# A change to a kernel

A Trainium2 kernel in raw Bass. Each change is traced through the code before it is run; then its result is given, and at the end why.

## The inputs

From the reference program:

~~~python
D_MODEL = 1024
BATCH = 1
SEQ = 256
DEPTH = 1
N_Q_HEADS = 16
N_KV_HEADS = 2
HEAD_DIM = 64
Q_PER_KV = N_Q_HEADS // N_KV_HEADS
WINDOW = 128
BLOCK = 128
ROPE_THETA = 500000.0
ROPE_DIM = HEAD_DIM // 4
ATTN_W = N_Q_HEADS * HEAD_DIM
KV_W = N_KV_HEADS * HEAD_DIM
CONV_CH = D_MODEL
CONV_WIDTH = 31
D_FF = 2816
PLE_DIM = 256
EPS = 1e-6
NEG_INF = -1e30
SPLIT_SIZES = (ATTN_W, KV_W, KV_W, 2 * CONV_CH, 2 * D_MODEL)
D_IN = sum(SPLIT_SIZES)
N_MOD = 9
GLA_HEADS = 4
GLA_DK = D_MODEL // 2
GLA_DV = D_MODEL
GLA_HK = GLA_DK // GLA_HEADS
GLA_HV = GLA_DV // GLA_HEADS
GLA_RANK = 16
GLA_TAU = 16.0
GLA_CHUNK = 64
FOX_HEADS = 16
FOX_HD = D_MODEL // FOX_HEADS
FOX_W = FOX_HEADS * FOX_HD
Q_BLOCK = 128
SPLITS = (GLA_DK, GLA_DK, GLA_DV, GLA_RANK, GLA_DV, FOX_W, FOX_W, FOX_W, FOX_HEADS, D_MODEL, D_MODEL)
IN_COLS = 2 * GLA_DK + 2 * GLA_DV + GLA_RANK + 3 * FOX_W + FOX_HEADS + 2 * D_MODEL
_drawn_inputs = setup_inputs
def setup_inputs(seed=0):
    out = dict(first_inputs(seed))
    for name, value in second_inputs(seed + 1).items():
        if name != "x":
            out[name + "_2"] = value
    return out
def setup_inputs(seed=0):
    import zlib
    import numpy as np
    out = dict(_drawn_inputs(seed))
    spreads = {}
    factors = {'mix_norm': 2.753,
     'q_norm': 8.0,
     'k_norm': 8.0,
     'sinks': 32.934,
     'dw_b': 4.133,
     'conv_ln_g': 3.019,
     'conv_ln_b': 8.0,
     'ffn2_norm': 3.12,
     'ple_gate_norm': 42.515,
     'g_post_2': 12.546,
     'b_a_2': 6.257,
     'b_f_2': 64.0,
     'g_gla_2': 29.6,
     'ple_norm': 6.191,
     'w_pb_2': 4.959}
    for name, (base, spread) in spreads.items():
        noise = np.random.default_rng([zlib.crc32(name.encode()), seed]).standard_normal(out[name].shape)
        drawn = base * np.exp(spread * noise) if base else spread * noise
        out[name] = __import__('jax').numpy.asarray(drawn.astype(out[name].dtype))
    for name, factor in factors.items():
        out[name] = (out[name] * factor).astype(out[name].dtype)
    return out
~~~

## The kernel

This version passes the check below. Parts that the changes do not touch are left out, as marked.

~~~python
from contextlib import ExitStack
import concourse.bass as bass
from concourse import mybir
F32 = mybir.dt.float32
F32R = mybir.dt.float32r
BF16 = mybir.dt.bfloat16
I32 = mybir.dt.int32
ALU = mybir.AluOpType
ACT = mybir.ActivationFunctionType
AX = mybir.AxisListType.X
P = 128
S = 256
T = S // P
D = 1024
KC = D // P
FF = 2816
FC = FF // P
HALF = 256
UPB = FF // HALF
UNIT = 1024
RING = 8
# ... lines 22 to 26 left out
HD = 64
GH = 4
# ... lines 29 to 96 left out
def two_blocks(nc, A, consts, out):
    ctx = ExitStack()
    with ctx:
        at = [nc.sbuf_base + 31 & ~31]
        def place(name, shape, dt=F32, base=None):
            size = 1
            for n in shape[1:]:
                size *= n
            size *= 2 if dt == BF16 else 4
            if base is None:
                base = at[0]
                at[0] += size + 31 & ~31
            return nc.alloc_sbuf_tensor_at(name, shape, dt, offset=base), base, base + (size + 31 & ~31)
        def keep(name, shape, dt=F32):
            return place(name, shape, dt)[0]
        raw, RAW0, e = place("raw", [P, RING, UNIT])
        w_lo, _, _ = place("w_lo", [P, RING, UNIT], F32R, RAW0)
        w_hi = keep("w_hi", [P, RING, UNIT], F32R)
        x = keep("x", [P, T, D])
        a_hi = keep("a_hi", [P, KC, S], F32R)
        a_lo = keep("a_lo", [P, KC, S], F32R)
        b_hi, B0, _ = place("b_hi", [P, KC, S], F32R)
        b_lo = keep("b_lo", [P, KC, S], F32R)
        m_hi, _, _ = place("m_hi", [P, D], F32R, B0)
        m_lo, _, _ = place("m_lo", [P, D], F32R, B0 + 8192)
        GT, GT0, _ = place("GT", [P, 3, D])
# ... lines 123 to 125 left out
        maskD = keep("maskD", [P, P], BF16)
        par = keep("par", [P, KC, NROW])
        csil = keep("csil", [P, KC])
        gain0 = keep("gain0", [P, KC])
        modA = keep("modA", [P, 3, KC])
        modB = keep("modB", [P, 3, KC])
        gq, GQ0, _ = place("gq", [P, HD])
        scaled_ident, _, _ = place("scaled_ident", [P, P], F32, GQ0)
        gk = keep("gk", [P, HD])
        sinkb = keep("sinkb", [P, NH])
# ... lines 136 to 145 stand in the diff
        nsink = keep("nsink", [P, NH])
        epsb = keep("epsb", [P, 3])
        half_ss = keep("half_ss", [P, 2])
        first_half = keep("first_half", [P, 4])
        root_bias = keep("root_bias", [P, 4])
        kd, KD0, _ = place("kd", [P, GH * S])
        shift, _, _ = place("shift", [P, KC, P], F32, KD0)
        junk, _, _ = place("junk", [P, D], F32, B0 + 12288)
        ys, _, _ = place("ys", [P, 2, 512], F32, KD0)
        ys_lo, _, _ = place("ys_lo", [P, 2, 512], F32R, KD0)
        at[0] += (RAW0 - at[0]) % 256
        ARENA2 = at[0]
        ada, ADA0, _ = place("ada", [P, 3, D])
        acc_m, ACC0, _ = place("acc_m", [P, 2, D])
        brow, BROW0, _ = place("brow", [1, D])
        ft, _, e = place("ft", [P, T, NFT], F32, GT0 + 4 * D)
        ft_lo, _, _ = place("ft_lo", [P, T, NFT], F32R, GT0 + 4 * D)
        ft_hi, _, e = place("ft_hi", [P, T, NFT], F32R, e)
        fw, _, e = place("fw", [96, NFT], F32, e)
        fws, _, e = place("fws", [96, NFT], F32R, e)
        assert e <= GT0 + 12 * D
        spec, _, _ = place("spec", [P, 2, 3, 512], F32, ADA0)
        fi, _, e = place("fi", [P, 3, S], F32, ACC0)
        fi_lo, _, _ = place("fi_lo", [P, 3, S], F32R, ACC0)
        fi_hi, _, e = place("fi_hi", [P, 3, S], F32R, e)
        ytmp, _, e = place("ytmp", [P, 512], F32, e)
        assert e <= BROW0
        ysq, _, _ = place("ysq", [P, 2, 512], F32, ACC0)
        y3, _, _ = place("y3", [M3 + 1, 2, 512], F32, BROW0)
        y3_lo, _, _ = place("y3_lo", [M3 + 1, 2, 512], F32R, BROW0)
        ARENA = at[0] + (RAW0 - at[0]) % 256
        hid_hi, _, e = place("hid_hi", [P, FC, S], F32R, ARENA)
        hid_raw, HR0, _ = place("hid_raw", [P, FC * S], F32, e)
        hid_lo, _, e = place("hid_lo", [P, FC, S], F32R, HR0)
        HB = e
        h, _, _ = place("h", [P, T, D], F32, HB)
        sg, _, e = place("sg", [P, 2, T, HALF], F32, HB)
        hid, _, e = place("hid", [P, 2, T, P], F32, e)
        turned_even, _, END = place("turned_even", [P, 4, 2, P], F32, e)
        turned_odd, _, _ = place("turned_odd", [P, 4, 2, P], F32, KD0)
        assert END <= nc.sbuf_usable_end, (END, nc.sbuf_usable_end)
        prow, _, e = place("prow", [NROW, D], F32, ARENA)
        grow8, _, _ = place("grow8", [KC, P], F32, e)
        csg, _, e = place("csg", [P, 2, T, HALF], F32, ARENA)
        cub, _, e = place("cub", [P, 2, T, HALF], F32, e)
# ... lines 191 to 197 left out
        wraw, _, v = place("wraw", [96, D], F32, U1)
        wst, _, v = place("wst", [96, D], F32R, v)
        assert v <= e
        qkv, Q0, e = place("qkv", [P, T, 1280], F32, e)
        gates, _, e = place("gates", [P, T, 2 * D], F32, e)
        lns, _, e = place("lns", [P, 16], F32, e)
        assert e <= END, (e, END)
        qT, _, _ = place("qT", [P, KC, S], F32, ARENA)
        cf, _, _ = place("cf", [P, KC, S], F32, ARENA)
        qsq, _, e = place("qsq", [P, T, 18, HD], F32, B0)
        rope, _, e = place("rope", [P, T, 4, 18, 8], F32, e)
        assert e <= GT0
        pr, _, e = place("pr", [P, 2, 512], F32, B0)
        pt, _, e = place("pt", [P, 2, 512], F32, e)
        kTz, _, e = place("kTz", [P, 2, 2, S], F32, e)
        kdup, _, e = place("kdup", [P, T, 2, 2, HD], F32, e)
        qs, _, e = place("qs", [P, T, NH], F32, e)
        nqs, _, e = place("nqs", [P, T, NH], F32, e)
        assert e <= GT0
        emb, _, e = place("emb", [P, T, D], F32, ARENA)
        grow, _, _ = place("grow", [P, D], F32, B0 + 4096)
        pin, _, _ = place("pin", [P, T, 256], F32, B0 + 12288)
        va, _, e = place("va", [P, T, D], F32, ARENA2)
        ra, _, e = place("ra", [P, T, D], F32, e)
        gates2, _, _ = place("gates2", [P, T, 2 * D], F32, ARENA2)
        qa, QA0, e = place("qa", [P, GH, S], F32, e)
        ka, _, e = place("ka", [P, GH, S], F32, e)
        ggla, _, e = place("ggla", [P, D], F32, e)
        bc, _, e = place("bc", [P, GH, S], F32, e)
        AT, _, e = place("AT", [P, 3, GH, P], F32, e)
        qb, _, e = place("qb", [AUG, NH, S], F32, e)
        kb, _, e = place("kb", [AUG, NH, S], F32, e)
        vb, _, e = place("vb", [P, T, D], F32, e)
        ga_ss, _, e = place("ga_ss", [P, 5, 8], F32, e)
        assert e <= nc.sbuf_usable_end
        glam, _, _ = place("glam", [P, NGLA, P], F32, GT0)
        zt, _, _ = place("zt", [P, T, 512], F32, B0)
        ya, _, e = place("ya", [P, GH, S], F32, B0 + 4096)
        la, _, e = place("la", [P, GH, S], F32, e)
        assert e <= GT0
        dd, _, e = place("dd", [P, 2, 512], F32, B0)
        gtmp, _, e = place("gtmp", [P, 512], F32, e)
        qk, _, e = place("qk", [P, GH * S], F32, e)
        lf, _, e = place("lf", [P, 3, T, NH], F32, B0 + 12288)
        Frow, _, e = place("Frow", [NH, 2, S], F32, e)
        smT, _, e = place("smT", [32, S], F32, e)
        assert e <= GT0
        pr2, _, e = place("pr2", [P, 2, 512], F32, QA0)
        pt2, _, e = place("pt2", [P, 2, 512], F32, e)
        oat, _, e = place("oat", [P, T, D], F32, e)
        ps = ctx.enter_context(nc.psum_tensor("ps", [P, 8, 512], F32))
        def acc(t, s):
            return ps[:, 2 * t + s, :]
# ... lines 251 to 261 left out
        def behind(t):
            return ps[:, 4 + 2 * t:6 + 2 * t, :].rearrange("p b n -> p (b n)")
# ... lines 264 to 267 left out
        def sem(name):
            if name not in sems:
                sems[name] = ctx.enter_context(nc.semaphore(name))
            return sems[name]
# ... lines 272 to 292 left out
        def ffn_units(wgu, wdn):
            up = [cols_units(wgu, j * HALF, 2 * HALF, FF + j * HALF) for j in range(UPB)]
            return up[0], row_units(wdn)
        ffn = [None] * 4
        ffn[0] = ffn_units(A["ffn1_wgu"][0], A["ffn1_wdown"][0])
# ... lines 298 to 310 left out
        ffn[1] = ffn_units(A["ffn2_wgu"][0], A["ffn2_wdown"][0])
        u_pp = row_units(A["ple_proj"][0])
        u_pg = row_units(A["ple_gate_w"][0])
        ffn[2] = ffn_units(A["w_gu1_2"][0], A["w_dn1_2"][0])
# ... lines 315 to 321 left out
        units.append(([v[:, :, 2048:2064], v[:, :, 6160:6176]], KC, 32))
# ... lines 323 to 325 left out
        u_pa = row_units(A["w_pa_2"][0])
        u_pb = row_units(A["w_pb_2"][0])
        u_wo2 = row_units(A["w_out_2"][0])
# ... lines 329 to 358 stand in the diff
            def __init__(self, part):
                self.part, self.at = part, 0
            def to(self, n):
                while self.at < min(n + LEAD, NU):
                    self.part(self.at)
                    self.at += 1
        NORM = {"f0": 0, "mix": 1, "f1": 2, "gate": 3, "f2": 4, "mix2": 5, "f3": 6}
        TURN = {"f0": 0, "mix": 1, "att": 2, "merge": 3, "f1": 4, "gate": 5, "f2": 6, "mix2": 7, "oa": 8, "att2": 9, "merge2": 10, "f3": 11}
        ONE_ROW = ["conv_ln_g", "conv_ln_b", "mix_norm", "ffn2_norm", "ple_gate_norm", "c_2"]
        MADE = {"merge": 0, "f2": 1, "mix2": 2, "oa": 3, "merge2": 4, "f3": 5}
# ... lines 369 to 376 left out
        FFN = ["f0", "f1", "f2", "f3"]
# ... lines 378 to 385 left out
        def pss_at(key, t, half=1):
            return {"f2": 2, "mix2": 6}[key] + 2 * t + half + 1 if key != "f3" else 10 + t + 1
        def ss_at(key, t, half=1):
# ... lines 389 to 393 left out
        def turn_to(key, t, c, n=1):
# ... lines 395 to 416 left out
        GROUPS = [(0, 4 * i, 4, 1) for i in range(4)] + [(1, 2 * i, 2, 2) for i in range(8)]
# ... lines 418 to 421 left out
        def score_bank(i):
            n, h0, nh, nk = GROUPS[i]
            return ps[:, 4, :].rearrange("p (h b k) -> p h b k", h=nh, b=nk)
        def mask_of(i, first):
            n, h0, nh, nk = GROUPS[i]
            blocks_ = const[:, C_W:C_D + P].rearrange("p (b k) -> p b k", k=P)
            blocks_ = blocks_[:, 2:3, :] if nk == 1 else blocks_[:, 0::2, :] if first else blocks_[:, 1:3, :]
            return blocks_.unsqueeze(1).to_broadcast([P, nh, nk, P])
# ... lines 430 to 435 left out
        def sink_masked_at(i):
            return sink_exps(i - 1) - 1
        @block.sync
# ... lines 439 to 449 stand in the diff
                    sp.dma_start(dst[:, :, 0:n // 2], src[0]).then_inc(landed[land_at[u]], 16)
                    sp.dma_start(dst[:, :, n // 2:n], src[1]).then_inc(landed[land_at[u]], 16)
            def gather_hidden(f, m, part, parts):
                n = min(2, UPB - 2 * m)
                if part == 0:
                    sp.wait_ge(sem("blocks_turned"), f * UPB + min(2 * m + 2, UPB))
                dst = gathered(m).rearrange("p (i b n) -> p i b n", i=4, b=n)
                for k in range(16 // parts * part, 16 // parts * (part + 1)):
                    i, q = k // 4, k % 4
                    sp.dma_start(dst[32 * q:32 * q + 32, i], turned(m)[32 * i:32 * i + 32, q, 0:n]).then_inc(sem(f"gathered{m % 2}"), 16)
# ... lines 460 to 471 left out
            for i in range(XQ):
                c = slice(i * XW, (i + 1) * XW)
                sp.dma_start(x[:, :, c], xs[:, :, c]).then_inc(sem(f"x_landed{i}"), 16)
# ... lines 475 to 482 left out
                    sp.wait_ge(sem("x_ready"), 25 + 2 * t + n)
# ... lines 484 to 486 left out
        def _(pool):
# ... lines 488 to 494 left out
            def tile_hi(key):
                g = MODS[key]
                for c, n in ((0, 1), (1, 1), (2, 2), (4, 2), (6, 2)):
                    pool.wait_ge(sem("shifted"), KC * T * g + c + n)
                    pool.tensor_copy(a_hi[:, c:c + n, 0:P], shift[:, c:c + n, :]).then_inc(sem("first_hi" if c == 0 else "act_hi"), 1)
# ... lines 500 to 541 left out
            for g in range(1, 3):
                pool.wait_ge(used, u_ap + 3 * g)
                pool.dma_start(GT[:, g, :], A["g_post_2"][0, g].partition_broadcast(P)).then_inc(sem("gpost_landed"), 16)
            for i in range(3):
                pool.wait_ge(used, u_cp + 2 * i)
                load_ada(ADA_F + i, ADA_F + i + 1)
            load_brow(1)
            pool.wait_ge(used, u_wo)
# ... lines 550 to 554 left out
            tile_hi("f2")
            load_ada(2 * ADA_F + 3, 3 * ADA_F)
            tile_hi("mix2")
            pool.wait_ge(sem("x_ready"), 20)
# ... lines 559 to 564 left out
            pool.dma_start(kb[HD:HD + 1, :, :], Frow[:, 1, :]).then_inc(sem("F_landed"), 16)
            tile_hi("f3")
        @block.scalar
        def _(act):
# ... lines 569 to 575 stand in the diff
                if tables[0] >= 1:
                    act.wait_ge(sem("table_used"), tables[0])
                tables[0] += 1
                act.activation(epsb[:, 1:2], epsb[:, 0:1], f).then_inc(sem("table_used"), 1)
            def square_root(key, dst, src, scale):
                act.activation(dst, src, ACT.Sqrt, scale=0.25 * scale, bias=epsb[:, 0:1]).then_inc(sem("sqrt_ready"), 1)
            def post_tile(key, t):
                act.activation(junk[:, :], wide(t), ACT.Square, accum_out=pss[:, t:t + 1]).then_inc(sem("pss_ready"), 1)
                act.wait_ge(sem("pss_ready"), pss_at(key, t))
                square_root(f"{key}_post{t}", rt[:, 1, t:t + 1], pss[:, t:t + 1], 1.0 / D)
            def post_squares(t, half):
                of = first_half[:, t:t + 1] if half == 0 else pss[:, t:t + 1]
                act.activation(junk[:, 512 * half:512 * half + 512], acc(t, half), ACT.Square, accum_out=of).then_inc(sem("pss_ready"), 1)
            def norm_squares(key, t):
                for half in range(2):
                    c = slice(512 * half, 512 * (half + 1))
                    of = first_half[:, 2 + t:3 + t] if half == 0 else ss[:, t:t + 1]
                    act.wait_ge(sem("x_ready"), 4 * (NORM[key] - 1) + 2 * t + half + 1)
                    act.activation(h[:, t, c], x[:, t, c], ACT.Square, accum_out=of).then_inc(sem("ss_ready"), 1)
            def biased_root(key, src, t, bias, count):
                act.wait_ge(sem("root_bias"), count)
                act.activation(rt[:, 1, t:t + 1], src[:, t:t + 1], ACT.Sqrt, scale=0.25 / D, bias=root_bias[:, bias:bias + 1])\
                   .then_inc(sem("sqrt_ready"), 1)
            def norm_tile(key, t):
                q = NORM[key]
                act.wait_ge(sem("x_ready"), 4 * q - 2 + 2 * t)
                act.activation(h[:, t, :], x[:, t, :], ACT.Square, accum_out=ss[:, t:t + 1]).then_inc(sem("ss_ready"), 1)
            def norm_root(key, t):
                act.wait_ge(sem("ss_ready"), ss_at(key, t))
# ... lines 605 to 609 left out
                    act.activation(h[:, t, :], x[:, t, :], ACT.Square, accum_out=ss[:, t:t + 1]).then_inc(sem("ss_ready"), 1)
            def tile_hi(key, t, c0=0, c1=KC):
                n = group(key)
                for c in range(c0, c1, n):
                    act.wait_ge(sem("turned"), 8 * TURN[key] + 4 * t + (c + n) // 2)
                    dst = a_hi[:, c:c + n, t * P:(t + 1) * P]
                    if key in MODS:
                        g = MODS[key]
                        if t == 1:
                            act.wait_ge(sem("act_lo"), 8 * TURN[key] + (c + n) // 2)
                        for k in range(c, c + n):
                            act.activation(shift[:, k, :], turn_to(key, t, k), ACT.Identity, scale=modA[:, g, k:k + 1], bias=modB[:, g, k:k + 1])                               .then_inc(sem("shifted"), 1)
                            if t == 1 and c == 0:
                                act.wait_ge(sem("shifted"), KC * (T * g + t) + k + 1)
                                act.activation(dst[:, k, :], shift[:, k, :], ACT.Copy).then_inc(sem("first_hi" if k == 0 else "act_hi"), 1)
                        if t == 0 or c == 0:
                            continue
                        act.wait_ge(sem("shifted"), KC * (T * g + t) + c + n)
                        i = act.activation(dst, shift[:, c:c + n, :], ACT.Copy)
                    elif key in SCALE_ROW:
                        for k in range(c, c + n):
                            i = act.activation(dst[:, k - c, :], turn_to(key, t, k), ACT.Copy, scale=gain(key, k))
                    else:
                        i = act.activation(dst, turn_to(key, t, c, n).rearrange("p (c n) -> p c n", c=n), ACT.Copy)
                    i.then_inc(sem("act_hi"), n // 2)
# ... lines 635 to 655 left out
                act.wait_ge(sem("first_tile"), done - 1)
                post_squares(0, 0)
                act.wait_ge(sem("first_tile"), done)
                post_squares(0, 1)
                act.wait_ge(sem("pss_ready"), pss_at(prev, 0))
# ... lines 661 to 663 left out
                act.wait_ge(sem("ss_ready"), ss_at(key, 0))
# ... lines 665 to 667 left out
                act.wait_ge(sem("first_tile"), done + 1)
# ... lines 669 to 671 left out
                act.wait_ge(sem("pss_ready"), pss_at(prev, 1))
# ... lines 673 to 681 left out
            def ffn_part(f):
                up, dn = ffn[f]
                for j in range(UPB):
# ... lines 685 to 695 left out
                    for t in range(T):
                        if j >= 2:
                            act.wait_ge(sem("hid_ready"), f * UPB + j - 1)
                        act.activation(sg[:, j % 2, t, :], acc(t, j % 2)[:, 0:HALF], ACT.Silu,
                                       scale=rstd[:, t:t + 1] if f < 2 else 1.0).then_inc(sem("silu_ready"), 1)
# ... lines 701 to 716 left out
            def weigh2(i):
                n, h0, nh, nk = GROUPS[i]
# ... lines 719 to 776 left out
            def weigh(i):
                n, h0, nh, nk = GROUPS[i]
# ... lines 779 to 787 left out
                for q in range(nh):
                    act.activation(pr[:, i % 2, q * L:(q + 1) * L], ps[:, 4, q * L:(q + 1) * L], ACT.Exp, bias=s[:, 1, q:q + 1],
                                   scale=qs[:, n, h0 + q:h0 + q + 1], accum_out=s[:, 2, q:q + 1]).then_inc(sem("a1_exp"), 1)
# ... lines 791 to 811 left out
            for slot in range(NMIX):
# ... lines 813 to 846 left out
                for t in range(T):
# ... lines 848 to 854 left out
                    elif kind == "qkv":
# ... lines 856 to 858 left out
                        act.activation(qsq[:, t, 8 * j:8 * j + n // HD, :].rearrange("p h d -> p (h d)"), acc(t, p % 2)[:, 0:n],
                                       ACT.Square, scale=r).then_inc(sem("mix_evac"), 1)
                    else:
                        if slot == NMIX - 1 and t == 1:
                            turned_hi("att", cs=range(2))
                        act.activation(gates[:, t, 512 * j:512 * j + 512], acc(t, p % 2), ACT.Copy, scale=r).then_inc(sem("mix_evac"), 1)
            turned_hi("att", cs=range(2, KC))
            for k in range(KC):
# ... lines 867 to 869 left out
                if 2 <= k < 6:
                    act.wait_ge(sem("yn_turned"), k - 1)
                    for c in range(2 * k - 4, 2 * k - 2):
                        g, b = ROW[("conv_ln_g", 0)], ROW[("conv_ln_b", 0)]
                        act.activation(cf[:, c, :], ps[:, LN_BANKS[k - 2], (c % 2) * S:(c % 2 + 1) * S], ACT.Silu,
                                       scale=par[:, c, g:g + 1], bias=par[:, c, b:b + 1]).then_inc(sem("cf_ready"), 1)
                    act.wait_ge(sem("cf_ready"), c + 1)
                    act.activation(b_hi[:, c - 1:c + 1, :], cf[:, c - 1:c + 1, :], ACT.Copy).then_inc(sem("b_hi_ready"), 1)
            act.activation(st[:, 0, 0, 0:T], rstd[:, :], ACT.Sigmoid)
            for half in range(2):
                for t in range(T):
                    v = gates[:, t, D * half:D * half + D]
                    act.activation(v, v, ACT.Sigmoid).then_inc(sem("gates_ready"), 1)
# ... lines 883 to 885 left out
            tile_hi("merge", 0)
            tile_hi("merge", 1)
            w.to(u_wo + KC + 2)
            folded_tiles("f1")
            ffn_part(1)
# ... lines 891 to 899 stand in the diff
            act.wait_ge(sem("first_tile"), FIRST_TILE["emb"])
            for n in range(2):
                c = slice(512 * n, 512 * (n + 1))
                act.activation(h[:, 0, c], ps[:, 4 + n, :], ACT.Sigmoid, scale=rstd[:, 0:1]).then_inc(sem("gate_ready"), 1)
            w.to(u_pg + KC + 1)
            for n in range(2):
                c = slice(512 * n, 512 * (n + 1))
                of = first_half[:, 2:3] if n == 0 else ss[:, 0:1]
# ... lines 908 to 920 stand in the diff
            def between(b):
                if b == 2:
                    act.wait_ge(sem("z_turned"), 1)
                    act.activation(qa[:, :, :].rearrange("p h n -> p (h n)"), ps[:, 4:6, :].rearrange("p b n -> p (b n)"), ACT.Copy)\
# ... lines 925 to 935 left out
            act.wait_ge(sem("first_tile"), FIRST_TILE["narrow"])
            act.activation(smT[:, 0:P], narrow_rows(0), ACT.Copy).then_inc(sem("mix2_evac"), 1)
            for b in BLOCKS2:
                u1 = after2(b)
                if b == 1:
                    act.wait_ge(used, u1)
                    for t in range(T):
                        act.activation(zt[:, t, :], acc(t, 1), ACT.Copy, scale=GDK ** -0.5).then_inc(sem("mix2_evac"), 1)
                    w.to(u1 + 2)
                    continue
                if b == 0:
                    act.wait_ge(used, u1)
                    act.activation(smT[:, P:S], narrow_rows(1), ACT.Copy).then_inc(sem("mix2_evac"), 1)
# ... lines 949 to 958 left out
                for t in range(T):
# ... lines 960 to 966 left out
                    elif b in (7, 8, 9, 10):
                        i = act.activation(heads_of(b, t, 0), src[0:HD, :].rearrange("p (h n) -> p h n", n=S), ACT.Copy,
                                           scale=HD ** -0.5 if b < 9 else 1.0)
# ... lines 970 to 1003 left out
            for half in range(2):
                for t in range(T):
                    v = gates2[:, t, D * half:D * half + D]
                    act.activation(v, v, ACT.Sigmoid).then_inc(sem("gates2_ready"), 1)
# ... lines 1008 to 1016 left out
            act.wait_ge(sem("first_tile"), FIRST_TILE["f3"])
            post_tile("f3", 0)
            act.wait_ge(sem("first_tile"), FIRST_TILE["f3"] + 1)
            act.activation(junk[:, 0:512], acc(1, 0), ACT.Square, accum_out=half_ss[:, 0:1]).then_inc(sem("ss_ready"), 1)
            act.wait_ge(used, ffn[3][1] + FC)
            act.activation(junk[:, 512:], acc(1, 1), ACT.Square, accum_out=pss[:, 1:2]).then_inc(sem("pss_ready"), 1)
            act.wait_ge(sem("pss_ready"), pss_at("f3", 1))
            act.wait_ge(sem("emb_ready"), T + 1)
            act.activation(rt[:, 1, 1:2], pss[:, 1:2], ACT.Sqrt, scale=0.25 / D, bias=half_ss[:, 1:2]).then_inc(sem("sqrt_ready"), 1)
        @block.vector
        def _(dve):
# ... lines 1028 to 1035 stand in the diff
                steps[0] += 1
                ins.then_inc(sem("dve_step"), 1)
                dve.wait_ge(sem("dve_step"), steps[0])
            def rsqrt(dst, src, scale, tmp, signal=None, count=0):
                v, a = tmp[0], tmp[1]
                then(dve.tensor_scalar(v, src, scale, EPS, ALU.mult, ALU.add))
                then(dve.tensor_scalar(dst.bitcast(I32), v.bitcast(I32), -0.5, 1597463007.0, ALU.mult, ALU.add))
                for n in range(3):
                    then(dve.tensor_tensor(a, dst, dst, ALU.mult))
                    then(dve.scalar_tensor_tensor(a, a, -0.5, v, ALU.mult, ALU.mult))
                    i = dve.scalar_tensor_tensor(dst, a, 1.5, dst, ALU.add, ALU.mult)
                    if n == 2 and signal is not None:
                        i.then_inc(signal, 1)
                        dve.wait_ge(signal, count)
                    else:
                        then(i)
# ... lines 1052 to 1068 left out
            def small(r, n=2):
                return [rt[:, 0, 0:n], rt[:, 1, 0:n]]
# ... lines 1071 to 1095 left out
            def tile_lo(key, t, c0=0, c1=KC):
                n = group(key)
                for c in range(c0, c1, n):
                    dve.wait_ge(sem("act_hi"), 8 * TURN[key] + 4 * t + (c + n) // 2)
                    dst = a_lo[:, c:c + n, t * P:(t + 1) * P]
                    hf = a_hi[:, c:c + n, t * P:(t + 1) * P].bitcast(F32)
                    if key in SCALE_ROW:
                        for k in range(c, c + n):
                            i = dve.scalar_tensor_tensor(dst[:, k - c, :], turn_to(key, t, k), gain(key, k), hf[:, k - c, :], ALU.mult, ALU.subtract)
                    elif key in MODS:
                        i = dve.tensor_tensor(dst, shift[:, c:c + n, :], hf, ALU.subtract)
                    else:
                        i = dve.tensor_tensor(dst, turn_to(key, t, c, n).rearrange("p (c n) -> p c n", c=n), hf, ALU.subtract)
                    i.then_inc(sem("act_lo"), n // 2)
# ... lines 1110 to 1128 left out
            def post_and_norm(prev, key, end):
# ... lines 1130 to 1167 left out
                dve.wait_ge(sem("ss_ready"), ss_at(key, 1, 0))
# ... lines 1169 to 1171 left out
                dve.wait_ge(sem("x_ready"), 4 * NORM[key])
# ... lines 1173 to 1177 left out
            def row_scales(key):
                q = NORM[key]
                dve.wait_ge(sem("ss_ready"), 2 * q + 2)
                rsqrt(rstd[:, :], ss[:, :], 1.0 / D, small(rt), sem("rstd_ready"), q + 1)
            def add_to_x(key, factor, t, end=None):
                if t == 0:
                    dve.wait_ge(sem("first_tile"), FIRST_TILE[key])
                else:
                    dve.wait_ge(used, end)
                for n in range(2):
                    c = slice(512 * n, 512 * (n + 1))
                    dve.scalar_tensor_tensor(x[:, t, c], acc(t, n), factor, x[:, t, c], ALU.mult, ALU.add).then_inc(sem("x_ready"), 1)
            def folded_tiles(prev, key, factor, end, ahead=0):
                add_to_x(prev, factor, 0)
                tile_lo(key, 0, 0, 4)
                add_to_x(prev, factor, 1, end)
# ... lines 1194 to 1200 stand in the diff
                    if units_between and c % 2 == 0 and c > 0:
                        w.to(c // 2 - 2 + c // 4)
                    dve.wait_ge(sem("act_hi"), 8 * k + c // 2 * 2 + 2)
                    src = ps[:, banks(key)[c // 2], (c % 2) * S:(c % 2 + 1) * S]
                    hf = hi[:, c, :].bitcast(F32)
                    if key == "f0":
                        i = dve.scalar_tensor_tensor(lo[:, c, :], src, gain(key, c), hf, ALU.mult, ALU.subtract)
                    else:
                        i = dve.tensor_tensor(lo[:, c, :], src, hf, ALU.subtract)
                    i.then_inc(sem("act_lo"), 1)
            def ffn_part(f):
                up, dn = ffn[f]
                for j in range(UPB):
# ... lines 1214 to 1229 left out
                    for t in range(T):
# ... lines 1231 to 1233 left out
                        dst, gate, up_rows = hid[:, :, t, :], *(b.rearrange("p (c n) -> p c n", n=P) for b in (sg[:, j % 2, t, :], acc(t, j % 2)[:, HALF:]))
# ... lines 1235 to 1322 left out
            def heaviest2(i):
                n, h0, nh, nk = GROUPS[i]
# ... lines 1325 to 1330 left out
            def take_values2(i):
                n, h0, nh, nk = GROUPS[i]
# ... lines 1333 to 1339 left out
            def heaviest(i):
                n, h0, nh, nk = GROUPS[i]
# ... lines 1342 to 1352 left out
            def take_values(i):
                n, h0, nh, nk = GROUPS[i]
# ... lines 1355 to 1529 left out
            for k in range(KC):
                w.to(u_ap + k + 4)
                if k >= 4:
                    c = 2 * k - 8
                    dve.wait_ge(sem("b_hi_ready"), k - 3)
                    for k in range(c, c + 2):
                        dve.tensor_tensor(b_lo[:, k, :], cf[:, k, :], b_hi[:, k, :].bitcast(F32), ALU.subtract).then_inc(sem("b_ready"), 1)
            w.to(u_cp + 4)
            dve.wait_ge(used, u_cp)
# ... lines 1539 to 1543 left out
            w.to(u_wo + KC + 2)
            folded_tiles("wo", "f1", 1.0, u_wo + KC)
            ffn_part(1)
            dve.wait_ge(sem("pin_hi"), 1)
# ... lines 1548 to 1591 stand in the diff
            ffn_part(2)
            post_and_norm("f2", "mix2", ffn[2][1] + FC)
            qf, kf, bf = (b_[:, :, :].rearrange("p h n -> p (h n)") for b_ in (qa, ka, bc))
            def by_head(v):
# ... lines 1596 to 1721 left out
            dve.wait_ge(used, u_pb)
# ... lines 1723 to 1729 left out
            dve.wait_ge(sem("pss_ready"), pss_at("f3", 0))
# ... lines 1731 to 1735 left out
            dve.wait_ge(sem("ss_ready"), ss_at("f3", 1) + 1)
            dve.tensor_scalar(half_ss[:, 1:2], half_ss[:, 0:1], 0.25 / D, 0.25 * EPS, ALU.mult, ALU.add).then_inc(sem("emb_ready"), 1)
            gated("f3", 1, 0)
            dve.wait_ge(sem("pss_ready"), pss_at("f3", 1))
            gated("f3", 1, 1)
            a, v, r = rt[:, 1, 1:2], rt[:, 0, 1:2], prs[:, 1:2]
            dve.wait_ge(sem("emb_ready"), T + 1)
            then(dve.scalar_tensor_tensor(v, pss[:, 1:2], 0.25 / D, half_ss[:, 1:2], ALU.mult, ALU.add))
            dve.wait_ge(sem("sqrt_ready"), ROOTS.index("f3_post1") + 1)
            then(dve.reciprocal(r, a))
            then(dve.scalar_tensor_tensor(a, v, r, a, ALU.mult, ALU.add))
            then(dve.reciprocal(r, a))
            post_sum("f3", 1, 0)
            post_sum("f3", 1, 1)
# ... lines 1750 to 1756 stand in the diff
                pe.wait_ge(lo_ready, u + 1)
                for kk in range(nk):
                    kc = k0 + kk
                    if chunks_of is not None:
                        act_ready(chunks_of, kc)
                    if kk == 1 and midway is not None:
# ... lines 1763 to 1768 left out
                i.then_inc(used, 1)
            def standing_unit(u, k0, banks_of):
                _, nk, n = units[u]
                pe.wait_ge(lo_ready, u + 1)
# ... lines 1773 to 1780 left out
                i.then_inc(used, 1)
            def narrow_unit(u, t):
                pe.wait_ge(lo_ready, u + 1)
# ... lines 1784 to 1794 left out
            def row_half(u, kc, t, last, hi, lo, bank):
                a = [v[:, kc, t * P:(t + 1) * P] for v in (hi, lo)]
                for x_, w_ in ((0, w_hi), (0, w_lo), (1, w_hi)):
                    for n in range(2):
                        i = pe.matmul(ps[:, bank + 2 * t + n, :], a[x_], slot(u, w_, 0, D, 512 * n, 512 * (n + 1)),
                                      start=kc == 0 and x_ == 0 and w_ is w_hi, stop=kc == last and x_ == 1)
                return i
# ... lines 1802 to 1822 left out
            def last_rows(u0, n, hi, lo, bank=0, late=None, halves=False):
                for k in range(n - SKEW, n):
                    pe.wait_ge(lo_ready, u0 + k + 1)
                    i = row_half(u0 + k, k, 0, n - 1, hi, lo, bank)
                i.then_inc(sem("first_tile"), 1)
                if halves:
                    for k in range(n - SKEW, n - 2):
                        row_half(u0 + k, k, 1, n - 1, hi, lo, bank).then_inc(used, 1)
                    for half in range(2):
                        for k in range(n - 2, n):
                            i = row_quarter(u0 + k, k, 1, half, n - 1, hi, lo)
                            if half == 1:
                                i.then_inc(used, 1)
                        if half == 0:
                            i.then_inc(sem("first_tile"), 1)
                    return
                for k in range(n - SKEW, n):
                    if k >= n - 2 and late is not None:
                        late(k - n + 2)
                    row_half(u0 + k, k, 1, n - 1, hi, lo, bank).then_inc(used, 1)
            def tile_ready(key, t, kc):
                n = group(key)
                if key in MODS and kc == 0:
                    pe.wait_ge(sem("first_lo"), T * MODS[key] + t + 1)
                else:
                    pe.wait_ge(sem("act_lo"), 8 * TURN[key] + 4 * t + (kc // n + 1) * n // 2)
            def first_rows(u0, key, src, n, hi, lo, bank=0, all_of=False):
                for t in range(T):
                    for k in range(SKEW):
                        if t == 0 and k == SKEW - 1 and src is not None:
                            turn_tile(key, src, 1)
                        pe.wait_ge(lo_ready, u0 + k + 1)
                        tile_ready(key, t, KC - 1 if all_of else k)
                        i = row_half(u0 + k, k, t, n - 1, hi, lo, bank)
                        if t == T - 1:
                            i.then_inc(used, 1)
            def first_cols(u0, dst, key, src, turn_at, n=4, behind_tile=None):
                for t in range(T):
                    for i in range(n):
                        if t == 0 and i == turn_at:
                            turn_tile(key, src, 1)
                        pe.wait_ge(lo_ready, u0 + i + 1)
                        for kk in range(2):
                            kc = 2 * (i % 4) + kk
                            if i < 4:
                                tile_ready(key, t, kc)
                            to = dst(t, i // 4)
                            a = [v[:, kc, t * P:(t + 1) * P] for v in (a_hi, a_lo)]
                            pe.matmul(to, a[0], slot(u0 + i, w_hi, kk, 512), start=kc == 0, stop=False)
                            pe.matmul(to, a[0], slot(u0 + i, w_lo, kk, 512), start=False, stop=False)
                            ins = pe.matmul(to, a[1], slot(u0 + i, w_hi, kk, 512), start=False, stop=kc == KC - 1)
                        if t == T - 1:
                            ins.then_inc(used, 1)
                    if t == 0 and turn_at == n:
                        turn_tile(key, src, 1)
                    if behind_tile is not None:
                        behind_tile(t)
            def turn_tile(key, src, t, c0=0, c1=KC):
                n = group(key)
                for c in range(c0, c1, n):
                    of = c // 4 + 1
                    if key in SCALE_ROW:
                        pe.wait_ge(sem("x_ready"), 4 * (NORM[key] - 1) + 2 * t + of)
                    else:
                        pe.wait_ge(sem("h_ready"), 4 * MADE[key] + 2 * t + of)
                    if t == 1 and n == 2:
                        pe.wait_ge(sem("act_lo"), 8 * TURN[key] + (c + n) // 2)
                    for k in range(c, c + n):
                        if key in MODS and t == 0:
                            i = pe.matmul(turn_to(key, t, k), x[:, t, k * P:(k + 1) * P], scaled_ident[:, :], start=True, stop=True)
                        else:
                            i = pe.transpose(turn_to(key, t, k), src[:, t, k * P:(k + 1) * P], ident)
                    i.then_inc(sem("turned"), n // 2)
            def busy(n, bank):
                for _ in range(n):
                    pe.matmul(ps[:, bank, :].rearrange("p (h k) -> p h k", k=P), identb[:, :], maskD[:, :].unsqueeze(1).to_broadcast([P, 4, P]),
                              start=True, stop=True, skip_group_check=True)
# ... lines 1900 to 1913 left out
            def ffn_part(f, late=None):
                up, dn = ffn[f]
                for j in range(UPB):
# ... lines 1917 to 1925 stand in the diff
                        if f == 0 and j == 0 and i == 3:
                            pe.wait_ge(sem("prow_landed"), 16 * (4 + len(ONE_ROW)))
                            for c in range(KC):
                                ins = pe.transpose(ps[:, 7, c * NROW:(c + 1) * NROW], prow[:, c * P:(c + 1) * P], ident[0:NROW, 0:NROW])
                            ins.then_inc(sem("params_turned"), 1)
                        if i == 3:
                            sum_mods(FFN[f], j)
# ... lines 1933 to 1984 left out
            def score_heads2(i):
                n, h0, nh, nk = GROUPS[i]
                L = nk * P
                bank = ps[:, 4, :]
# ... lines 1989 to 2007 left out
            def weighted_values2(i):
                n, h0, nh, nk = GROUPS[i]
# ... lines 2010 to 2017 left out
            def score_heads(i):
                n, h0, nh, nk = GROUPS[i]
                L = nk * P
                bank = ps[:, 4, :]
# ... lines 2022 to 2038 left out
            def weighted_values(i):
                n, h0, nh, nk = GROUPS[i]
# ... lines 2041 to 2168 left out
            for k in range(KC):
# ... lines 2170 to 2175 left out
                i.then_inc(used, 1)
# ... lines 2177 to 2193 left out
            def turn_gate(part):
                pe.wait_ge(sem("mod_taken"), 6)
                turn_tile("gate", x, 0, 4 * part, 4 * part + 4)
            ffn_part(1, late=turn_gate)
            for t in range(T):
                pe.wait_ge(sem("x_ready"), 4 * (NORM["gate"] - 1) + 2 * t + 2)
                for k in range(2):
                    pe.wait_ge(lo_ready, u_pp + k + 1)
                    i = row_half(u_pp + k, k, t, 1, b_hi, b_lo, 0)
                    if t == T - 1:
# ... lines 2204 to 2215 stand in the diff
            turn_tile("mix2", h, 0)
            def gla_scores(i):
                if i >= 1:
# ... lines 2219 to 2383 left out
~~~

## The check

Each version is built for the chip and then run in the instruction-level simulator with its race detector on. The run must end, and the outputs must be finite and agree with the reference within bounds. A version can fail by a data race, a semaphore race, a deadlock, NaN or inf, wrong values, a read of memory that it has not written, or a refusal by the build. The simulator fills memory that was never written with NaN and refuses most reads of bytes that still belong to an earlier tile.

## Change 1, to the kernel above

~~~diff
--- before.py
+++ after.py
@@ -136,10 +136,8 @@
         bfb = keep("bfb", [P, NH])
         baT = keep("baT", [P, GH])
         wa2 = keep("wa2", [16, 512])
-        ss = keep("ss", [P, 2])
-        rstd = keep("rstd", [P, 2])
-        pss = keep("pss", [P, 2])
-        prs = keep("prs", [P, 2])
+        sums = keep("sums", [P, 4, 8])
+        ss, rstd, pss, prs = (sums[:, k, 0:2] for k in range(4))
         rt = keep("rt", [P, 3, 36])
         rs36 = keep("rs36", [P, 36])
         st = keep("st", [P, 4, 6, 4])
@@ -329,30 +327,42 @@
         ffn[3] = ffn_units(A["w_gu2_2"][0], A["w_dn2_2"][0])
         NU = len(units)
         EXTRA = 6
-        held = range(u_wo2, u_wo2 + EXTRA)
-        home, freed_by, last_user = [], [], [None] * RING
+        own = {u_pg + 2: 0, u_pg + 3: 1}
+        own.update({u_wo2 + k: 2 + k for k in range(EXTRA)})
+        home, freed_by, last_user, turn_of = [], [], [None] * RING, 0
         for u in range(NU):
-            if u in held:
-                home.append(RING + u - u_wo2)
+            if u in own:
+                home.append(None)
                 freed_by.append(None)
             else:
-                r = (u - (EXTRA if u >= u_wo2 else 0)) % RING
+                r = turn_of % RING
+                turn_of += 1
                 home.append(r)
                 freed_by.append(last_user[r])
                 last_user[r] = u
-        raw2, _, e = place("raw2", [P, EXTRA, UNIT], F32, QA0)
-        w_lo2, _, _ = place("w_lo2", [P, EXTRA, UNIT], F32R, QA0)
-        w_hi2, _, e = place("w_hi2", [P, EXTRA, UNIT], F32R, e)
+        raw_own, lo_own, hi_own = [], [], []
+        at_own = [ARENA + 8 * S * 4, HR0 + 8 * S * 4] + [QA0 + 8 * D * k for k in range(EXTRA)]
+        for k, base in enumerate(at_own):
+            raw_own.append(place(f"raw_own{k}", [P, UNIT], F32, base)[0])
+            v, _, e = place(f"lo_own{k}", [P, UNIT], F32R, base)
+            lo_own.append(v)
+            v, _, e = place(f"hi_own{k}", [P, UNIT], F32R, e)
+            hi_own.append(v)
         assert e <= HB
         def room(u, ring, extra):
-            return extra[:, u - u_wo2] if u in held else ring[:, home[u]]
+            return extra[own[u]] if u in own else ring[:, home[u]]
         count = [0] * (RING + EXTRA // 2)
         need, land_at = [], []
         for u in range(NU):
-            which = RING + (u - u_wo2) // 2 if u in held else home[u]
+            if u in own:
+                which = RING + (own[u] if own[u] < 2 else (own[u] - 2) // 2)
+            else:
+                which = home[u]
             count[which] += 16 * len(units[u][0])
-            need.append(32 if u in held else count[which])
+            need.append(count[which])
             land_at.append(which)
+        for k in range(0, EXTRA, 2):
+            need[u_wo2 + k] = need[u_wo2 + k + 1]
         landed = [sem(f"raw_landed{r}") for r in range(RING + EXTRA // 2)]
         hi_ready, lo_ready, used = sem("w_hi_ready"), sem("w_lo_ready"), sem("unit_used")
         class Stream:
@@ -439,11 +449,13 @@
         def _(sp):
             def load_unit(u):
                 src, nk, n = units[u]
+                if u == u_pg + 2:
+                    sp.wait_ge(used, ffn[1][1] + 18)
                 if u == u_wo2:
                     sp.wait_ge(used, u_pa + 3)
                 if freed_by[u] is not None:
                     sp.wait_ge(used, freed_by[u] + 1)
-                dst = room(u, raw, raw2)[:, 0:nk * n].rearrange("p (c n) -> p c n", c=nk)
+                dst = room(u, raw, raw_own)[:, 0:nk * n].rearrange("p (c n) -> p c n", c=nk)
                 if len(src) == 1:
                     sp.dma_start(dst, src[0]).then_inc(landed[land_at[u]], 16)
                 else:
@@ -569,7 +581,7 @@
             def hi_part(u):
                 _, nk, n = units[u]
                 act.wait_ge(landed[land_at[u]], need[u])
-                act.activation(room(u, w_hi, w_hi2)[:, 0:nk * n], room(u, raw, raw2)[:, 0:nk * n], ACT.Copy).then_inc(hi_ready, 1)
+                act.activation(room(u, w_hi, hi_own)[:, 0:nk * n], room(u, raw, raw_own)[:, 0:nk * n], ACT.Copy).then_inc(hi_ready, 1)
             w = Stream(hi_part)
             tables = [0]
             def load_table(f):
@@ -891,9 +903,10 @@
             act.wait_ge(sem("pin_turned"), 1)
             act.activation(b_hi[:, 0:2, :].rearrange("p c n -> p (c n)"), ps[:, 4, :], ACT.Copy).then_inc(sem("pin_hi"), 1)
             folded_tiles("gate", ahead=u_pg + 2)
-            w.to(u_pg + 6)
+            act.wait_ge(used, u_pp + 2)
             for t in range(T):
                 act.activation(emb[:, t, :], wide(t), ACT.Square, accum_out=pss[:, t:t + 1]).then_inc(sem("pss_ready"), 1)
+            w.to(u_pg + 6)
             act.wait_ge(sem("rstd_ready"), NORM["gate"] + 1)
             act.activation(st[:, 0, 0, 0:T], rstd[:, :], ACT.Sigmoid)
             w.to(u_pg + KC)
@@ -908,13 +921,17 @@
                 act.wait_ge(sem("x_ready"), 13 + n)
                 act.activation(h[:, 0, c], x[:, 0, c], ACT.Square, accum_out=of).then_inc(sem("ss_ready"), 1)
             w.to(u_pg + KC + 2)
+            tile_hi("f2", 0)
             act.wait_ge(used, u_pg + KC)
-            act.activation(h[:, 1, :], behind(1), ACT.Sigmoid, scale=rstd[:, 1:2]).then_inc(sem("gate_ready"), 1)
-            tile_hi("f2", 0)
+            for n in range(2):
+                c = slice(512 * n, 512 * (n + 1))
+                act.activation(h[:, 1, c], acc(1, n), ACT.Sigmoid, scale=rstd[:, 1:2]).then_inc(sem("gate_ready"), 1)
             load_table(ACT.Sqrt)
+            w.to(u_pg + KC + 3)
             norm_tile("f2", 1)
             norm_root("f2", 1)
             load_table(ACT.Silu)
+            w.to(u_pg + KC + 4)
             tile_hi("f2", 1)
             ffn_part(2)
             post_and_norm("f2", "mix2", ffn[2][1] + FC)
@@ -1028,8 +1045,8 @@
             def lo_part(u):
                 _, nk, n = units[u]
                 dve.wait_ge(hi_ready, u + 1)
-                dve.tensor_tensor(room(u, w_lo, w_lo2)[:, 0:nk * n], room(u, raw, raw2)[:, 0:nk * n],
-                                  room(u, w_hi, w_hi2)[:, 0:nk * n].bitcast(F32), ALU.subtract).then_inc(lo_ready, 1)
+                dve.tensor_tensor(room(u, w_lo, lo_own)[:, 0:nk * n], room(u, raw, raw_own)[:, 0:nk * n],
+                                  room(u, w_hi, hi_own)[:, 0:nk * n].bitcast(F32), ALU.subtract).then_inc(lo_ready, 1)
             w = Stream(lo_part)
             steps = [0]
             def then(ins):
@@ -1194,7 +1211,8 @@
                 tile_lo(key, 0, 4)
                 w.to(ahead)
                 tile_lo(key, 1)
-                row_scales(key)
+                if key != "gate":
+                    row_scales(key)
             def turned_lo(key, hi=a_hi, lo=a_lo, units_between=False, cs=range(KC)):
                 k = TURN[key]
                 for c in cs:
@@ -1548,44 +1566,40 @@
             dve.tensor_tensor(b_lo[:, 0:2, :].rearrange("p c n -> p (c n)"), ps[:, 4, :],
                               b_hi[:, 0:2, :].rearrange("p c n -> p (c n)").bitcast(F32), ALU.subtract).then_inc(sem("pin_lo"), 1)
             folded_tiles("f1", "gate", 0.5, ffn[1][1] + FC, ahead=u_pg + 2)
+            dve.wait_ge(sem("ss_ready"), 2 * NORM["gate"] + 2)
+            dve.wait_ge(sem("pss_ready"), 2)
+            rsqrt(sums[:, 1:4:2, 0:2], sums[:, 0:4:2, 0:2], 1.0 / D, [rt[:, k, 0:4].rearrange("p (a b) -> p a b", b=2) for k in range(2)],
+                  sem("rstd_ready"), NORM["gate"] + 1)
             w.to(u_pg + 6)
-            dve.wait_ge(sem("pss_ready"), 2)
             dve.wait_ge(sem("grow_landed"), 16)
-            rsqrt(prs[:, :], pss[:, :], 1.0 / D, small(rt))
-            for t in range(T):
+            for t in (1, 0):
                 dve.scalar_tensor_tensor(emb[:, t, :], wide(t), prs[:, t:t + 1], grow[:, :], ALU.mult, ALU.mult).then_inc(sem("emb_ready"), 1)
-            w.to(u_pg + KC)
             dve.wait_ge(sem("emb_ready"), T)
-            def gate_emb(t):
-                dve.wait_ge(sem("gate_ready"), t + 2)
-                then(dve.tensor_tensor(h[:, t, :], h[:, t, :], emb[:, t, :], ALU.mult))
-            def emb_sum(t, n):
-                c = slice(512 * n, 512 * (n + 1))
-                dve.tensor_tensor(x[:, t, c], x[:, t, c], h[:, t, c], ALU.add).then_inc(sem("x_ready"), 1)
-            for n in range(2):
-                c = slice(512 * n, 512 * (n + 1))
-                dve.wait_ge(sem("gate_ready"), n + 1)
-                then(dve.tensor_tensor(h[:, 0, c], h[:, 0, c], emb[:, 0, c], ALU.mult))
-                dve.tensor_tensor(x[:, 0, c], x[:, 0, c], h[:, 0, c], ALU.add).then_inc(sem("x_ready"), 1)
+            def gate_sum(t):
+                for n in range(2):
+                    c = slice(512 * n, 512 * (n + 1))
+                    dve.wait_ge(sem("gate_ready"), 2 * t + n + 1)
+                    then(dve.tensor_tensor(h[:, t, c], h[:, t, c], emb[:, t, c], ALU.mult))
+                    dve.tensor_tensor(x[:, t, c], x[:, t, c], h[:, t, c], ALU.add).then_inc(sem("x_ready"), 1)
+            gate_sum(0)
+            w.to(u_pg + KC - 1)
             dve.wait_ge(sem("ss_ready"), ss_at("f2", 0, 0))
             then(dve.tensor_scalar(root_bias[:, 2:3], first_half[:, 2:3], 1.0 / D, EPS, ALU.mult, ALU.add))
-            w.to(u_pg + KC + 1)
             dve.wait_ge(sem("ss_ready"), ss_at("f2", 0))
             then(dve.scalar_tensor_tensor(rt[:, 0, 0:1], ss[:, 0:1], 1.0 / D, root_bias[:, 2:3], ALU.mult, ALU.add))
             factor = row_root(rstd[:, 0:1], rt[:, 0, 0:1], rt[:, 1, 0:1])
             dve.wait_ge(sem("x_ready"), 14)
             scaled_turn("f2", factor)
-            gate_emb(1)
+            w.to(u_pg + KC + 2)
             chunk_lo("f2", 0, 0)
             chunk_lo("f2", 0, 1)
-            emb_sum(1, 0)
-            tile_lo("f2", 0, 2, 4)
-            emb_sum(1, 1)
-            w.to(u_pg + KC + 2)
-            tile_lo("f2", 0, 4)
+            tile_lo("f2", 0, 2)
+            gate_sum(1)
+            w.to(u_pg + KC + 3)
             tile_root("f2", 1)
             dve.wait_ge(sem("x_ready"), 16)
             normalise("f2", 1)
+            w.to(u_pg + KC + 4)
             chunk_lo("f2", 1, 0)
             chunk_lo("f2", 1, 1)
             tile_lo("f2", 1, 2)
@@ -1750,7 +1764,7 @@
         @block.tensor
         def _(pe):
             def slot(u, buf, kk, n, c0=0, c1=None):
-                a = room(u, buf, w_hi2 if buf is w_hi else w_lo2)[:, kk * n:(kk + 1) * n]
+                a = room(u, buf, hi_own if buf is w_hi else lo_own)[:, kk * n:(kk + 1) * n]
                 return a[:, c0:c1 if c1 is not None else n]
             def col_unit(u, k0, dst, hi=a_hi, lo=a_lo, midway=None, chunks_of=None):
                 _, nk, n = units[u]
@@ -1917,9 +1931,9 @@
                     if j >= 2:
                         pe.wait_ge(sem("hid_ready"), f * UPB + j - 1)
                     if j == 0 and f > 0:
-                        first_cols(up, acc, FFN[f], x if f == 1 else h, (0, 2, 3, 5)[f], 6 if f == 3 else 4)
+                        first_cols(up, acc, FFN[f], x if f == 1 else h, 2 if f == 1 else 5, 4 if f == 1 else 6)
                         continue
-                    for i in range(2 if f == 3 and j == 1 else 0, 4):
+                    for i in range(2 if f >= 2 and j == 1 else 0, 4):
                         if f == 0 and j == 0 and i in (1, 2):
                             turn("f0", x, (i + 1,))
                         col_unit(up + 4 * j + i, 2 * i, lambda t: acc(t, j % 2), chunks_of=FFN[f] if j == 0 else None)
@@ -2204,12 +2218,19 @@
                         i.then_inc(used, 1)
                 if t == 0:
                     turn_tile("gate", x, 1)
-            first_rows(u_pg, "gate", None, KC, a_hi, a_lo, bank=4, all_of=True)
-            last_rows(u_pg, KC, a_hi, a_lo, bank=4)
-            pe.wait_ge(sem("emb_ready"), T)
-            busy(6, 0)
-            pe.wait_ge(sem("gate_ready"), T + 1)
-            turn_tile("f2", h, 0)
+            tile_ready("gate", 0, KC - 1)
+            for k in range(KC):
+                pe.wait_ge(lo_ready, u_pg + k + 1)
+                i = row_half(u_pg + k, k, 0, KC - 1, a_hi, a_lo, 4)
+            i.then_inc(sem("first_tile"), 1)
+            pe.wait_ge(sem("emb_ready"), 1)
+            for k in range(KC):
+                tile_ready("gate", 1, k)
+                if k == KC - 2:
+                    pe.wait_ge(sem("emb_ready"), T)
+                    pe.wait_ge(sem("gate_ready"), T)
+                    turn_tile("f2", h, 0)
+                row_half(u_pg + k, k, 1, KC - 1, a_hi, a_lo, 0).then_inc(used, 1)
             ffn_part(2)
             pe.wait_ge(sem("mod_taken"), 9)
             busy(4, 7)
~~~

### Trace

1. The hunks in order.
 - `ss`, `rstd`, `pss`, `prs` become slices of one tensor `sums` [P,4,8].
 - `held` becomes `own`: units `u_pg+2`, `u_pg+3` get private rooms 0 and 1 in the hidden buffers. The six `u_wo2` units get rooms 2..7. `home`, `freed_by`, `need` and `land_at` are recomputed.
 - `load_unit`, `hi_part`, `lo_part` and `slot` use the new lists. SP gains `sp.wait_ge(used, ffn[1][1] + 18)`.
 - ACT: a wait on `used`, `w.to` calls moved, `tile_hi("f2", 0)` moved ahead, and the tile 1 gate read from `acc(1, n)` in two halves.
 - DVE: one four-wide `rsqrt` replaces two, `emb` is made in order 1, 0, and `gate_sum` replaces three pieces.
 - PE: `first_cols` for f2 becomes six units with turn at 5. The gate is two plain loops, tile 0 in banks 4,5 and tile 1 in banks 2,3, with the f2 turn inside; `busy(6, 0)` is removed.

2. `sums`: the old four tensors padded to 32 bytes each, 128 in all; the new one is 4·8·4 = 128. No growth. `sums[:, 1:4:2, 0:2]` picks rows 1 and 3 (`rstd`, `prs`) and `sums[:, 0:4:2, 0:2]` rows 0 and 2 (`ss`, `pss`). Both are [P,2,2], with partitions from dim 0 only, as the Trainium skill on SBUF requires. The temporaries `rt[:, k, 0:4]` have the same shape. Bitcasts stay 4-byte.

3. Are both inputs written before the joint `rsqrt`? It follows `ss_ready >= 2*3+2 = 8` and `pss_ready >= 2`. The signal is `rstd_ready` at 4, the value that `row_scales` gave for gate, and that call is skipped for "gate" only. DVE waits for the signal itself, so `prs` is landed before the `emb` lines read it.

4. Private rooms. `at_own` has 2+6 = 8 entries. Room 0 is ARENA+8192..16384, room 1 HR0+8192..16384. `emb` ends at ARENA+2·1024·4 = ARENA+8192, so they touch without overlap. `hid_hi` and `hid_lo` chunks are 1024 bytes; the rooms cover chunks 8..15. The last end is QA0+49152, as before (24576+24576), so the assert is unchanged.

5. Can SP overwrite hidden chunks still in use? Down unit k reads chunk k. `used >= ffn[1][1]+18` means units 0..17 are done; in `last_rows` the tile 0 half precedes the tile 1 half that increments. The Trainium skill on TensorE says matmuls complete in program order. Chunks 8..15 are dead. Their next writers belong to ffn 2, behind `blocks_turned`, and the PE reads these rooms in the gate, before ffn 2. Closed.

6. Landing counts, `RING + EXTRA // 2` = 11. Index 8 takes `u_pg+2` (need 16), then `u_wo2`, `u_wo2+1` (32, 48; both set to 48). Index 9 is alike with `u_pg+3`. Index 10 takes 16, 32, both 32. Can a `u_wo2` landing satisfy the wait for 16? SP issues those only after `used >= u_pa + 3`, which follows the gate matmuls that needed `lo_ready` of `u_pg+2`. The Trainium skill on DMA warns about in-flight transfers sharing a semaphore; the pairs that do wait for their full sum. Closed.

7. Ring. `u_pp` = d+22 and `u_pg` = d+24, where d = `ffn[1][1]`. With two units out of rotation, `u_pg+4` is freed by d+18, `u_pg+7` by d+21, up+0 (`u_pg+8`) by `u_pp`, up+2 by `u_pg`, up+3 by `u_pg+1`, up+4 by `u_pg+4`, up+7 by `u_pg+7`, up+8 by up+0. None is later than before, so the new ring places alone make SP wait for no later unit.

8. PSUM. Tile 0 of the gate: `row_half(..., 4)` writes banks 4+0+n = 4,5. Its guard `tile_ready("gate", 0, KC - 1)` is the one `all_of=True` gave for those banks. Tile 1: bank 0+2+n = 2,3, which hold the tile 1 ple product. ACT's squares of `wide(t)` are finished when `pss_ready >= 2` passes; DVE then makes `emb[:, 1]` first, and PE waits `emb_ready >= 1`. So banks 2,3 are read out, taking `wide(t)` as the banks of `acc(t, ·)` (its definition is left out). DVE's `emb[:, 0]` reads banks 0,1 meanwhile: no shared bank.

9. The f2 turn at k == 6. Where does `turn_to` put it? Its lines are left out. The old turn waited for banks 0..7 to be consumed; now banks 2,3 hold an open sum. In `first_cols` the tile 1 turn for f2 is issued in the middle of the open group at `acc(0, 1)`, and both tiles' sums use banks 0..3, which points to 4..7 for f keys. Banks 4,5 are released by `gate_ready >= 2`. Banks 6,7 are not written by the new gate, and the gate turn's readers are covered by `tile_ready("gate", 1, k)`. No conflict follows from the printed lines.

10. Does overwriting `a_hi` tile 0 for f2 race with the gate? The f2 hi writers wait on `turned`/`shifted`, which follow the turn, which follows every tile 0 gate matmul. Tile 1 columns are rewritten only after the turn inside `first_cols`, past the whole gate.

11. `gate_ready`: tile 0 gives 1,2; tile 1 gives 3,4; `gate_sum` waits 2t+n+1. `x_ready` gets 13,14 then 15,16, so `norm_tile("f2", 1)` at 4·4−2+2 = 16 still comes after DVE read `h[:, 1]`. `first_tile` still gets exactly one increment here.

12. Could PE and ACT block each other? At k == 6 `used` is `u_pg+6`, so units up to `u_pg+13` can be loaded. `LEAD` is left out; call it L. Before the squares that feed `scaled_turn`, ACT does `w.to(u_pg + KC + 1)`, reaching `u_pg+8+L`: fine for L up to 5. DVE's `w.to(u_pg + KC - 1)` reaches less. Before `gate_ready`, ACT's `w.to(u_pg + KC)` needs PE to pass k of 1 to 3, which needs only `emb_ready >= 1`; DVE issues that after `w.to(u_pg + 6)`, whose ring units need only earlier ones.

13. Is `w.to(u_pg + KC + 4)` before `tile_hi("f2", 1)` too far? It reaches up+3+L, and up+8 needs up+0 used, which waits for tile 1: L must be at most 4. The kept call `w.to(u_cp + 4)` before a wait on `used >= u_cp` fits L = 4 with eight slots. The constant is unseen, so this remains a residual risk.

14. `first_cols` for f2: units 4,5 go to `acc(t, 1)` chunks 0..3, and j == 1 resumes at `range(2, 4)`, chunks 4..7; no half is skipped or doubled. Unit up+4 is needed before the turn; DVE's `w.to(u_pg + KC + 3)` reaches up+2+L before normalising tile 1, enough for L ≥ 2. Tile 1 writes banks 2,3 after the turn, which follows `x_ready` 16 and hence ACT's reads of `acc(1, n)`. Closed.

15. The removed `busy(6, 0)` only wrote bank 0 with its group check skipped; nobody printed reads it.

16. No fault was found. The riskiest new access is the gate's tile 1 sum in banks 2,3 over the ple product, closed by `pe.wait_ge(sem("emb_ready"), 1)` with the order `for t in (1, 0)`. What remains is the unseen `LEAD` (a deadlock if above 4) and `turn_to` banks. The forecast is a pass.

Verdict before the run: it passes the check (chance of passing: 80 in 100).

### Result

The version passed the check. It also gave the right result on a Trainium2 chip.

## Why change 1 passed

A near version failed with a data race:

~~~text
PsumBankConflict: PSUM bank conflict (core 0): Activation READ(ps) and the earlier PE WRITE(ps) both use PSUM bank 2, partitions 0-31, and nothing orders them: the earlier instruction is PE instruction #2803 and engine Activation is only synchronized with PE instructions through #2792.
Prior Instruction I-10043 :  PE Matmult out=[dt.float32@ps_set+1024:[[4096, 128], [1, 512]]] in=[dt.float32r@w_hi_51_set+1024:[[8192, 128], [1, 512]], dt.float32r@b_lo_56_set+384:[[2048, 128], [1, 128]]] start_tensor_calc=False stop_tensor_calc=True tile_size=(128, 128) tile_position=(0, 0) 
[cut]
~~~

From that version to this one:

~~~diff
--- before.py
+++ after.py
@@ -137,6 +137,6 @@
         baT = keep("baT", [P, GH])
         wa2 = keep("wa2", [16, 512])
-        sums, SUMS0, _ = place("sums", [P, 4, 8])
-        ss, rstd, pss, prs = (place(name, [P, 2], F32, SUMS0 + 32 * k)[0] for k, name in enumerate(("ss", "rstd", "pss", "prs")))
+        sums = keep("sums", [P, 4, 8])
+        ss, rstd, pss, prs = (sums[:, k, 0:2] for k in range(4))
         rt = keep("rt", [P, 3, 36])
         rs36 = keep("rs36", [P, 36])
@@ -904,4 +904,5 @@
             act.activation(b_hi[:, 0:2, :].rearrange("p c n -> p (c n)"), ps[:, 4, :], ACT.Copy).then_inc(sem("pin_hi"), 1)
             folded_tiles("gate", ahead=u_pg + 2)
+            act.wait_ge(used, u_pp + 2)
             for t in range(T):
                 act.activation(emb[:, t, :], wide(t), ACT.Square, accum_out=pss[:, t:t + 1]).then_inc(sem("pss_ready"), 1)
~~~

The change moves ACT's squares of `wide(t)` ahead of `w.to(u_pg + 6)`. In the kernel before the change, that call likely ordered them indirectly: a late enough unit lands only after SP has waited on `used` for an older one. The amount depends on the omitted `LEAD`.

`act.wait_ge(used, u_pp + 2)` replaces that ordering. The ple product increments `used` only under `if t == T - 1`, so a count of `u_pp + 2` means both units are finished for both tiles.

The near version lacks this line. Its message reports an Activation read of bank 2 against PE #2803, with Activation synchronized only through #2792. The PE operand decodes as the ple product's end: `b_lo` at +384 is 1·256+128, so chunk 1 of tile 1; ps+1024 is bank 2; and the stop flag is set. The reader is likely the square of `wide(1)`; the message cuts off before naming it.

That nothing orders the two accesses comes from the message. That a read and a write by two engines on one bank and quadrant collide comes from the Trainium skill on PSUM.

After the squares, `pss_ready`, the order `(1, 0)` and `emb_ready >= 1` protect banks 2 and 3 until the gate's tile 1 sum overwrites them. The other differing lines, the `sums` views, were not run apart from this wait.

The trace in hindsight. The forecast was right, but the deciding line was only listed in step 1 and never tested. Step 8 covers the later hazard, the gate overwriting banks 2 and 3 after they are read, and omits the earlier one: ACT reading before the ple product is finished.

Step 12 is false at "needs PE to pass k of 1 to 3": `u_pg+2` and `u_pg+3` are out of the ring, so k 2 and 3 free nothing. With `LEAD` 4 the last unit is `up+3`, freed by `u_pg+1`, k = 1; with 3 it is k = 0; with 5 it is k = 4. With 5 the step's last claim fails too: DVE's `w.to(u_pg + 6)` would reach `up+2`, freed by `u_pg`, which PE finishes only after the `emb_ready` that DVE issues behind that call.

Steps 8, 9, 12, 13 and 14 rest on the omitted `wide`, `turn_to` and `LEAD`. The pass and the chip run show no hang or wrong result from them in those runs.

To carry over. When a stream-advance call is moved past a PSUM read, check whether its ring waits were what ordered that read after the PE write, and look for a direct wait on the last matmul's increment in its place.
